# A change to a kernel

A Trainium2 kernel in raw Bass. Each change is traced through the code before it is run; then its result is given, and at the end why.

## The inputs

From the reference program:

~~~python
D_MODEL = 1024
BATCH = 1
SEQ = 1024
DEPTH = 1
GLA_HEADS = 4
GLA_DK = 64
GLA_DV = 128
GLA_RANK = 16
GLA_TAU = 16.0
GLA_CHUNK = 64
SGU_GROUPS = 4
SGU_DC = 128
SGU_CHUNK = 128
D_FF = 4 * D_MODEL
EPS = 1e-6
GLA_QK = GLA_HEADS * GLA_DK
GLA_V = GLA_HEADS * GLA_DV
SGU_W = SGU_GROUPS * SGU_DC
D_MIX = GLA_V + SGU_W
IN_SIZES = (GLA_QK, GLA_QK, GLA_V, GLA_V, GLA_RANK, GLA_RANK, SGU_W, SGU_W)
D_IN = GLA_QK * 2 + GLA_V * 2 + GLA_RANK * 2 + SGU_W * 2
SPLIT_POINTS = (GLA_QK, 2 * GLA_QK, 2 * GLA_QK + GLA_V, 2 * GLA_QK + 2 * GLA_V,
                2 * GLA_QK + 2 * GLA_V + GLA_RANK, 2 * GLA_QK + 2 * GLA_V + 2 * GLA_RANK,
                2 * GLA_QK + 2 * GLA_V + 2 * GLA_RANK + SGU_W)
_first_inputs = first_inputs
_narrow_inputs = first_inputs
D_MIX_2 = 2 * D_MODEL
D_SSM = D_MIX_2 // 2
SSM_HEAD_DIM = 64
SSM_HEADS = D_SSM // SSM_HEAD_DIM
SSM_GROUPS = 2
SSM_HEADS_PER_GROUP = SSM_HEADS // SSM_GROUPS
D_STATE = 128
D_CONV = 5
CHUNK = 128
def setup_inputs(seed=0):
    out = dict(first_inputs(seed))
    for name, value in second_inputs(seed + 1).items():
        if name != "x":
            out[name + "_2"] = value
    for name, value in third_inputs(seed + 2).items():
        if name != "x":
            out[name + "_3"] = value
    return out
def setup_inputs(seed=0):
    import zlib
    import numpy as np
    out = dict(_drawn_inputs(seed))
    spreads = {}
    factors = {}
    for name, (base, spread) in spreads.items():
        noise = np.random.default_rng([zlib.crc32(name.encode()), seed]).standard_normal(out[name].shape)
        drawn = base * np.exp(spread * noise) if base else spread * noise
        out[name] = __import__('jax').numpy.asarray(drawn.astype(out[name].dtype))
    for name, factor in factors.items():
        out[name] = (out[name] * factor).astype(out[name].dtype)
    return out
~~~

## The kernel

This version passes the check below. Parts that the changes do not touch are left out, as marked.

~~~python
import math
from contextlib import ExitStack
from itertools import chain, islice
import numpy as np
import concourse.bass as bass
from concourse import mybir
F32 = mybir.dt.float32
F32R = mybir.dt.float32r
I32 = mybir.dt.int32
ALU = mybir.AluOpType
ACT = mybir.ActivationFunctionType
AX = mybir.AxisListType
ADD, SUB, MUL, MAX, MIN = ALU.add, ALU.subtract, ALU.mult, ALU.max, ALU.min
ALPHA = 2.0 ** 0.25
S = 1024
NT = 8
class Table:
    def __init__(self, sems):
        self.sems, self.at, self.frees = sems, {}, {}
# ... lines 20 to 23 left out
    def inc(self, sem, *event, free=None):
        n = self.n[sem] = self.n.get(sem, 0) + 1
        self.at[event] = (self.sems[sem], n)
        if free is not None:
            self.freed_by.setdefault(free, []).append((self.sems[sem], n))
        return self.sems[sem], 1
    def now(self, sem, *event):
        self.at[event] = (self.sems[sem], self.n.get(sem, 0))
# ... lines 32 to 39 left out
    def also(self, sem, free):
        self.freed_by.setdefault(free, []).append(self.last(sem))
# ... lines 42 to 46 left out
        self.at[event] = (self.sems[sem], n)
# ... lines 48 to 57 left out
    def take(self, key, hold=False):
        for _ in self.tiles:
            self.i = (self.i + 1) % len(self.tiles)
            if self.i not in self.held:
                break
        else:
            raise RuntimeError("no buffer is free")
        if hold:
            self.held.add(self.i)
        return self.put(self.i, key)
# ... lines 68 to 72 left out
    def of(self, *key):
        return self.tiles[self.place.get(key, 0)]
# ... lines 75 to 81 left out
class Engine:
    def __init__(self, i, at, queue=None):
        self.i, self.at, self.queue, self.seen = i, at, queue, {}
    def wait_ge(self, sem, n):
        if n > self.seen.get(id(sem), 0):
            self.i.wait_ge(sem, n)
            self.seen[id(sem)] = n
    def take(self, ring, *key, hold=False):
        t = ring.take(key, hold)
        self.vacant(ring, *key)
        return t
# ... lines 93 to 95 left out
    def dma(self, out, in_, *event, free=None):
        sem = self.at.next_dma(self.queue)
        self.wait_ge(*self.at.last(sem))
        self.i.dma_start(out, in_).then_inc(*self.at.landed(sem, *event, free=free))
# ... lines 100 to 106 left out
        self.activation, self.copy, self.mul = i.activation, i.copy, i.mul
# ... lines 108 to 123 left out
def weave(*parts):
    live = [[g, n, 0] for g, n in parts]
    while live:
        x = min(live, key=lambda x: (x[2] + 0.5) / x[1])
        x[2] += 1
        try:
            next(x[0])
        except StopIteration:
            live.remove(x)
def steps(g):
    for _ in g:
        pass
# ... lines 136 to 143 left out
def mms(e, out, pairs, first=True, last=True):
    n, ins = len(pairs), None
    for j, (l, r) in enumerate(pairs):
        ins = e.matmul(out, l, r, start=(first and j == 0), stop=(last and j == n - 1), skip_group_check=True)
    return ins
def half(th):
    return slice(th * 512, th * 512 + 512)
# ... lines 151 to 155 left out
def program(nc, A, out, ctx):
# ... lines 157 to 161 left out
    YM = dram("ym_scratch", [2048, S], F32, kind="Internal").ap()
# ... lines 163 to 168 left out
    at = Table({k: ctx.enter_context(nc.semaphore(n)) for k, n in sems.items()})
# ... lines 170 to 177 left out
    ones = sbt(ctx, [128, 128])
# ... lines 179 to 183 left out
    PD = Ring([ctx.enter_context(nc.psum_tensor(f"pd{i}", [128, 512], F32)) for i in range(4)])
# ... lines 185 to 187 left out
    def ring(c, n, shape, dt=F32):
        r = Ring([sbt(c, shape, dt) for _ in range(n)])
        rings.append(r)
        return r
# ... lines 192 to 213 left out
    def pe_done(u):
        at.now("pe", "w_used", u.i)
# ... lines 216 to 224 left out
    def dve_unit(e):
# ... lines 226 to 233 left out
    def sp_unit(e):
# ... lines 235 to 241 left out
    def fm(e, u, m0, th, v, *key, hold=False):
        b = e.take(PD, *key, hold=hold)
        for k in range(8):
            e.wait_ge(*at["HTh", v, k, th])
            e.wait_ge(*at["HTl", v, k, th])
            ins = mms(e, b[:, :], three(u.h[:, k, m0:m0 + 128], u.l[:, k, m0:m0 + 128],
                                        HTh[:, k, half(th)], HTl[:, k, half(th)]), first=k == 0, last=k == 7)
        ins.then_inc(*at.inc("pe", *key))
    def tm(e, u, c0, n, tts, v, *key):
        b = e.take(PD, *key)
        for j, tt in enumerate(tts):
# ... lines 253 to 292 left out
    def pc(name, i=0):
        c = col[name] + i
        return PC[:, c:c + 1]
    ph = ExitStack()
# ... lines 297 to 342 left out
        e.tensor_scalar(pc("subln"), pc("subln"), 1.0 - LAM_INIT, None, MUL).then_inc(*at.inc("dve", "subln"))
# ... lines 344 to 348 left out
        for tt in range(NT):
# ... lines 350 to 352 left out
        for tt in range(NT):
# ... lines 354 to 361 left out
        for tt in range(th * 4, th * 4 + 4):
# ... lines 363 to 368 left out
    def dve_rstd(e, v, th):
        sl = slice(16 + th * 4, 20 + th * 4)
        e.wait_ge(*at["ss", v, th * 4 + 3])
        e.tensor_scalar(st[:, sl], ss[:, sl], 1.0 / 1024, 1e-6, MUL, ADD).then_inc(*at.inc("dve", "ms", v, th))
    def pool_rstd(e, v, th):
        sl = slice(16 + th * 4, 20 + th * 4)
# ... lines 375 to 410 left out
        for th in range(2):
# ... lines 412 to 414 left out
        for th in range(2):
            act_squares(e, X, v, th, ready)
        for th in range(2):
# ... lines 418 to 433 left out
        for tt in range(4):
            scaled(tt)
        dve_rstd(e, v, 1)
        for th in range(2):
# ... lines 438 to 499 left out
        for _ in range(n):
            turns(e)
    x_in = A["x"][0]
    ph = ExitStack()
# ... lines 504 to 506 left out
    ph = ExitStack()
# ... lines 508 to 541 left out
    G = [G0, vt0[:, :, :].rearrange("p (a t) c -> p a (t c)", a=2)]
# ... lines 543 to 585 left out
        for name, _ in FILL:
# ... lines 587 to 597 left out
        m, th = j % 2, j // 2
# ... lines 599 to 624 left out
        for name, _ in FILL:
# ... lines 626 to 639 left out
        for _ in FILL:
# ... lines 641 to 834 left out
    def dve_out(e, pt, s):
# ... lines 836 to 839 left out
        if s == 4:
            for hh in range(2):
                for th in range(2):
                    gs = G[pt][:, hh, half(th)]
# ... lines 844 to 875 left out
        for _ in range(n):
# ... lines 877 to 911 left out
        for th in range(2):
# ... lines 913 to 950 left out
    def dve_stage_gla(e):
# ... lines 952 to 975 left out
        def scale(gp, h):
# ... lines 977 to 1153 left out
    def dve_mlp(e):
# ... lines 1155 to 1175 left out
        def weighted(p):
            sl = slice(2 * p, 2 * p + 2)
# ... lines 1178 to 1188 left out
        def normed(p):
            sl = slice(2 * p, 2 * p + 2)
# ... lines 1191 to 1223 left out
        for tt in range(th * 4, th * 4 + 4):
# ... lines 1225 to 1235 left out
        for tt in pair(p):
            e.scalar_tensor_tensor(X[:, tt, :], X[:, tt, :], mean(tt), gr[:, :], op, MUL).then_inc(
                *at.inc("dve", "lnc", v, tt))
        for tt in pair(p):
# ... lines 1240 to 1244 left out
    ph = ExitStack()
# ... lines 1246 to 1275 left out
    def dense_ms(i):
        g, hf = i // 2, i % 2
        out_ = []
# ... lines 1279 to 1300 left out
    def pe_ssm_first(e):
        u = pe_unit(e, W2in, [(2560, 32)])
        cols, ms = dense_ms(0)[0]
        ud = pe_unit(e, W2in, cols)
        for th in range(2):
# ... lines 1306 to 1322 left out
        for tt in range(8):
# ... lines 1324 to 1339 left out
    def act_ssm_steps(e):
        a = e.take(Acc, "dtT", hold=True)
        for th in range(2):
# ... lines 1343 to 1349 left out
        e.activation(flat(wd), flat(wd), ACT.Exp, scale=-1.0).then_inc(*at.inc("act", "dtexp"))
        yield
        e.wait_ge(*at.last("act"))
        e.activation(flat(wd), flat(wd), ACT.Ln, bias=1.0).then_inc(*at.inc("act", "dtln"))
# ... lines 1354 to 1366 left out
        e.activation(ea[:, ::-1, 16:32], acs[:, :, 16:32], ACT.Exp).then_inc(*at.inc("act", "ea"))
    def dve_ssm_steps(e):
# ... lines 1369 to 1379 left out
        e.tensor_tensor(ddt[:, :, :], dt_[:, :, 0:16], dt_[:, :, 16:32], SUB).then_inc(*at.inc("dve", "ddt"))
# ... lines 1381 to 1389 left out
        e.tensor_tensor(flat(wd), b[:, 256:512], flat(acs), SUB).then_inc(*at.inc("dve", "wd0", free=("acs",)))
        e.wait_ge(*at["wd1"])
        e.tensor_tensor(flat(wd), flat(wd), flat(dt_), MUL).then_inc(*at.inc("dve", "wd"))
    def before_m(i, m):
        ms = [m_ for _, part in dense_ms(i) for m_ in part]
# ... lines 1395 to 1398 left out
    def pe_ssm_late(e, m):
        for th in range(2):
# ... lines 1401 to 1409 left out
            else:
# ... lines 1411 to 1414 left out
                for j in range(4):
                    sl = tile(th * 4 + j)
# ... lines 1417 to 1422 left out
        for cols, ms in dense_ms(i):
# ... lines 1424 to 1438 left out
    def act_ssm_late(e, i, m):
        CT, CB, Bt = BC[i // 2]
        for th in range(2):
            if m is None:
                pass
            elif m < 10:
# ... lines 1445 to 1447 left out
                e.copy(o, four(PB.of("xbcT", m, th))).then_inc(*at.inc("act", "xs", m, th, free=("xbcT", m, th)))
                if m < 8 and th == 1:
                    Acc.drop("xbc", m)
            else:
                e.wait_ge(*at["cb", i // 2, th])
                e.copy(CB[:, th * 4:th * 4 + 4, :], four(PB.of("cb", i // 2, th))).then_inc(
# ... lines 1454 to 1457 left out
    def act_ssm_dense(e, i):
        CT, CB, Bt = BC[i // 2]
        for _, ms in dense_ms(i):
            act_unit(e)
            for m in ms:
# ... lines 1463 to 1465 left out
                for th in range(2):
                    e.wait_ge(*at["xbc", m, th])
                    e.copy(pad2[:, 2 + th * 512:2 + th * 512 + 512], PD.of("xbc", m, th)[:, :]).then_inc(
# ... lines 1469 to 1473 left out
                e.activation(a[:, :], pad2[:, 0:S], ACT.Identity, scale=pc("cw2", m), bias=pc("cb2", m)).then_inc(
# ... lines 1475 to 1493 left out
    def dve_ssm_diag(e, g):
        for th in range(2):
            e.wait_ge(*at["CB", g, th])
        e.wait_ge(*at["dtsp"])
        for tt in range(NT):
# ... lines 1499 to 1503 left out
        e.wait_ge(*at["D"])
# ... lines 1505 to 1511 left out
        for _, ms in dense_ms(i):
# ... lines 1513 to 1528 left out
        for _, ms in dense_ms(i):
# ... lines 1530 to 1536 left out
    def pe_ssm_scan(e, i):
# ... lines 1538 to 1545 left out
        def states(n):
# ... lines 1547 to 1552 left out
            mms(e, b[:, 256:512], [(Bt[:, 7 - n, :], x[:, 1, :])]).then_inc(
# ... lines 1554 to 1565 left out
        for n in range(8):
# ... lines 1567 to 1572 left out
            if n:
# ... lines 1574 to 1576 left out
                mms(e, b[:, 256:512], [(CT[:, tile(7 - n)], St[n % 2][:, 256:512])]).then_inc(
# ... lines 1578 to 1583 left out
    def act_ssm_scan(e, i):
        def scaled(n):
            e.wait_ge(*at["strict"])
            e.wait_ge(*at["dA"])
            for r, tri, h0 in (("Rf", Uinc, 4 * i), ("Rb", Linc, 16 + 4 * i)):
                x = e.take(Er, r, i, n, hold=r == "Rf")
                for j in range(4):
                    e.mul(x[:, j, :], tri[:, :], dA[:, n, h0 + j:h0 + j + 1]).then_inc(*at.inc("act", r, i, n))
        def front(n):
            e.wait_ge(*at["seg", i, n])
            e.activation(Er.of("Rf", i, n)[:, :, :], four(PB.of("seg", i, n)), ACT.Exp).then_inc(
# ... lines 1595 to 1709 left out
    def pe_ssm_gate(e, i):
# ... lines 1711 to 1714 left out
        pe_done(u)
# ... lines 1716 to 1725 left out
    def dve_ssm_gate(e, i):
        dve_unit(e)
        for t4 in range(4):
            yield
    def sp_ssm_gate(e, i):
        sp_unit(e)
# ... lines 1732 to 1745 left out
    def act_ssm_out(e, g):
        for tt in range(8):
            e.wait_ge(*at["ymul", 2 * g + 1, tt // 4])
            e.wait_ge(*at.last("act"))
            e.activation(trs[:, :], y[:, tt, :], ACT.Square, accum_out=ss[:, tt:tt + 1]).then_inc(
                *at.inc("act", "yss", g, tt))
        yield from idle(4)
        for m in range(4):
            a = e.take(Acc, "yT", g, m)
            for th in range(2):
                e.wait_ge(*at["yT", g, m, th])
                e.mul(a[:, half(th)], PB.of("yT", g, m, th), pc("ssm_g", g * 4 + m)).then_inc(
# ... lines 1758 to 1778 left out
    def sp_ssm_out(e, g):
        yield from idle(4)
        for m in range(4):
            r = (g * 4 + m) * 128
            e.wait_ge(*at["yg", g, m, 1])
            e.dma(YM[r:r + 128, :], Acc.of("yT", g, m)[:, :], "ym2", g * 4 + m, free=("yT", g, m))
            yield
    def ssm_side(e, i, gate, dense, end):
        gated = gate(e, i)
        if i < 3:
            yield from dense(e, i + 1)
            yield from islice(gated, 2)
            yield from end(e, i + 1)
        yield from gated
    def ssm_stage(e, who, steps_, dense, end, scan, gate, out_, mul=None):
        weave((steps_(e), 32), (dense(e, 0), 32))
        steps(end(e, 0))
        for i in range(4):
# ... lines 1797 to 1799 left out
            weave((scan(e, i, ytok), 33), (side, [22, 38, 14, 4][i]))
            if mul:
                mul(e, i, ytok)
            if who:
                at.now(who, "ssm_end", i, who)
            if i % 2 == 1:
                side = ssm_side(e, 2, gate, dense, end) if i == 1 else iter(())
                weave((out_(e, i // 2), 10), (islice(side, 8), 8))
# ... lines 1808 to 1813 left out
    def act_stage_ssm(e):
        def mul(e, i, ytok):
            for n in range(2):
                Acc.drop("zg", i, n)
        ssm_stage(e, "act", act_ssm_steps, act_ssm_dense, act_ssm_dense_end,
                  lambda e, i, y_: act_ssm_scan(e, i), act_ssm_gate,
                  act_ssm_out, mul=mul)
    def dve_stage_ssm(e):
        dve_ssm_setup(e)
        ssm_stage(e, "dve", dve_ssm_steps, dve_ssm_dense, no(2), dve_ssm_scan, dve_ssm_gate, dve_ssm_out,
                  mul=dve_ssm_mul)
# ... lines 1825 to 1831 left out
    def sp_stage_ssm(e):
        sp_ssm_setup(e)
        def steps_(e):
            sp_unit(e)
            yield from idle(4)
        ssm_stage(e, None, steps_, sp_ssm_dense, no(2), no(33), sp_ssm_gate, sp_ssm_out)
    ph = ExitStack()
    WD = 1920
    bias = sbt(ph, [128, WD])
    QS = [sbt(ph, [128, S], F32R) for _ in range(2)]
    KS = [sbt(ph, [128, S], F32R) for _ in range(2)]
    KL = [sbt(ph, [128, S], F32R) for _ in range(2)]
# ... lines 1844 to 1850 stand in the diff
    LO, HI = slice(0, 64), slice(64, 128)
    def dve_att_setup(e):
        e.memset(epsc[:, :], 1e-5).then_inc(*at.inc("dve", "epsc"))
        e.memset(KL[0][HI, :].bitcast(F32), 0.0).then_inc(*at.inc("dve", "KL0"))
        e.memset(KL[1][LO, :].bitcast(F32), 0.0).then_inc(*at.inc("dve", "KL1"))
    def pool_att(e):
        e.iota(bias[:, :], pattern=[[-1, WD]], base=896, channel_multiplier=1,
# ... lines 1858 to 1937 stand in the diff
            for r in range(2):
                for ks in range(2):
                    e.wait_ge(*at["qkh", h, 1, ks])
                    e.wait_ge(*at["qkl", h, 1, ks])
            for r in range(2):
                e.wait_ge(*at[f"KL{r}"])
            e.wait_ge(*at["qkh", h, 0, tt // 4])
            e.wait_ge(*at["qkl", h, 0, tt // 4])
            for sh in range(2):
                for r in range(2):
                    if tt or h:
                        e.wait_ge(*at[("smax", h, tt - 1, r) if tt else ("smax", h - 1, 7, r)])
                    mms(e, PQt[r][:, half(sh)], [(QS[r][:, tile(tt)], KS[r][:, half(sh)]),
                                                 (QS[r][:, tile(tt)], KL[r][:, half(sh)])]).then_inc(
                        *at.inc("pe", "scores", h, tt, r))
        scores(0)
        yield
        scores(1)
        yield
        for tt in range(NT):
# ... lines 1958 to 1963 stand in the diff
                e.wait_ge(*at["diff", h, tt])
                s = SR.of("s", h, tt)
                transposed(e, b, [s[:, 0, tile(q2 * 4 + j)] for j in range(4)]).then_inc(*at.inc("pe", "wT", h, tt, q2))
            at.also("pe", ("s", h, tt))
            yield
            if tt % 4 == 3:
                th = tt // 4
                b = e.take(PD, "AV", h, th)
                for t in range(th * 4, th * 4 + 4):
                    for q2 in range(2):
                        e.wait_ge(*at["wTc", h, t, q2])
# ... lines 1975 to 1989 stand in the diff
                e.wait_ge(*at["smn", h, tt])
                e.activation(s[:, r, :], s[:, r, :], ACT.Exp, bias=x[:, 2 + r:3 + r],
                             accum_out=x[:, 4 + r:5 + r]).then_inc(*at.inc("act", "sexp", h, tt))
        def scaled(tt):
            s, x = SR.of("s", h, tt), sm.of("x", h, tt)
            e.wait_ge(*at["srec", h, tt])
            e.mul(s[:, 0, :], s[:, 0, :], x[:, 6:7]).then_inc(*at.inc("act", "p0", h, tt))
        scores(0)
        yield
        scaled(0)
        scores(1)
        yield
        for tt in range(NT):
            yield
            if tt < 7:
                scaled(tt + 1)
            if tt < 6:
                scores(tt + 2)
            yield
            e.wait_ge(*at["wT", h, tt, 0])
            if tt % 4 == 0 and (h or tt):
# ... lines 2011 to 2016 stand in the diff
                b = PD.of("AV", h, th)
# ... lines 2018 to 2043 stand in the diff
            e.tensor_scalar(x[:, 2:4], x[:, 0:2], -1.0, None, MUL).then_inc(*at.inc("dve", "smn", h, tt))
        def scaled(tt):
            x = sm.of("x", h, tt)
            e.wait_ge(*at["sexp", h, tt])
            e.reciprocal(x[:, 6:8], x[:, 4:6]).then_inc(*at.inc("dve", "srec", h, tt))
            e.wait_ge(*at["srec", h, tt])
            e.tensor_tensor(x[:, 5:6], x[:, 7:8], lam[:, 3:4], MUL).then_inc(*at.inc("dve", "slam", h, tt))
# ... lines 2051 to 2056 left out
        scores(0)
        yield
        scaled(0)
        scores(1)
        yield
        for tt in range(NT):
            mixed(tt)
            yield
            if tt < 7:
                scaled(tt + 1)
            if tt < 6:
                scores(tt + 2)
            yield
            e.wait_ge(*at["wT", h, tt, 1])
            if tt % 4 == 0 and (h or tt):
# ... lines 2072 to 2118 stand in the diff
            for _ in range(n):
# ... lines 2120 to 2134 stand in the diff
    lng, lnb = sbt(ph, [128, 1024]), sbt(ph, [128, 1024])
    BS2 = sbt(ph, [128, NT, 24])
    ph.close()
    def act_out2(e):
        act_fetch(e, stage2, YM[0:1024, :], "y2a", lambda k: [], lambda k: [])
        act_load_ht(e, stage2, "o2a", lambda k: ("y2a", k), ("stage", "att", "pe"))
        act_fetch(e, stage2, YM[1024:2048, :], "y2b", lambda k: [],
                  lambda k: [("HTh", "o2a", k, 0), ("HTl", "o2a", k, 0)])
# ... lines 2143 to 2147 left out
        def squares(p):
            for tt in pair(p):
                e.wait_ge(*at["ln2", tt])
                e.wait_ge(*at.last("act"))
                e.activation(PQt[0][:, :], X2[:, tt, :], ACT.Square, accum_out=ss[:, 16 + tt:17 + tt]).then_inc(
                    *at.inc("act", "ss", 3, tt))
        def scaled(p):
            for tt in pair(p):
# ... lines 2156 to 2158 left out
                e.mul(stage2[tt][:, :], X2[:, tt, :], st[:, 16 + tt:17 + tt]).then_inc(*at.inc("act", "xn", 3, tt))
# ... lines 2160 to 2168 left out
        at.also("act", ("sq", 3, 0, 0))
        at.also("act", ("sq", 3, 0, 1))
# ... lines 2171 to 2174 left out
    def dve_out2(e):
        dve_load_ht(e, stage2, "o2a", lambda k: ("y2a", k), ("stage", "att", "pe"))
# ... lines 2177 to 2198 left out
        def normed(p):
            dve_ln(e, X2, "ln2", p, lambda tt: mv[:, 2 * tt:2 * tt + 1], SUB, lng, lnb)
        def mean_square(p):
            sl = slice(16 + 2 * p, 18 + 2 * p)
            e.wait_ge(*at["ss", 3, 2 * p + 1])
            e.tensor_scalar(st[:, sl], ss[:, sl], 1.0 / 1024, 1e-6, MUL, ADD).then_inc(*at.inc("dve", "ms", 3, p))
        for n in range(3):
            dve_unit(e)
            for p in range(4):
                added(n, p)
        dve_unit(e)
# ... lines 2210 to 2220 left out
        dve_unit(e)
# ... lines 2222 to 2231 left out
    def pool_out2(e):
        def rstd(p):
            sl = slice(16 + 2 * p, 18 + 2 * p)
            e.wait_ge(*at["ms", 3, p])
            e.tensor_tensor(st[:, sl], st[:, sl], nhalf[:, 0:2], ALU.pow).then_inc(*at.inc("pool", "rstd", 3, p))
# ... lines 2237 to 2241 left out
    def sp_out2(e):
        sp_load_x(e, X2, XD, "x2")
        e.dma(lng[:, :], A["ln_g_2"][0].partition_broadcast(128), "lng")
        e.dma(lnb[:, :], A["ln_b_2"][0].partition_broadcast(128), "lnb")
        units_only(e, sp_unit, 8)
        sp_store_x(e, X2, XD, lambda tt: ("ln2", tt), "xd2")
    W3in = A["w_in_3"][0]
    ph = ExitStack()
    lb, lb1 = sbt(ph, [128, 8]), sbt(ph, [128, 8])
    Mi = sbt(ph, [128, 8, 128], I32)
    RB = [[sbt(ph, [128, S]) for _ in range(4)] + [sbt(ph, [128, NT, 128])] for _ in range(2)]
    vT = sbt(ph, [128, S])
    Dr_ = ring(ph, 3, [128, S])
    Zr = ring(ph, 3, [128, S])
    At = sbt(ph, [128, NT, 128])
    Sr = ring(ph, 2, [128, 128])
# ... lines 2258 to 2261 left out
    Pad = ring(ph, 1, [128, S + 30])
    Acc3 = ring(ph, 2, [128, S])
    Hs = ring(ph, 2, [128, 512])
    Zs = ring(ph, 1, [128, 512])
# ... lines 2266 to 2270 left out
    def taps(k, g):
        return pc("cw3a", 8 * k + g) if k < 16 else pc("cw3b", 8 * (k - 16) + g)
    def pe_conv_dense(e, g):
        u = pe_unit(e, W3in, [(g * 128, 128), (1024 + g * 128, 128)])
        for th in range(2):
            fm(e, u, 128, th, 3, "cglu", g, th)
# ... lines 2277 to 2288 left out
        for th in range(2):
# ... lines 2290 to 2295 left out
    def dve_conv_a(e, g):
        p = e.take(Pad, "cpad", g)
        e.wait_ge(*at["pad3"])
        for th in range(2):
# ... lines 2300 to 2307 left out
        for th in range(2):
            e.wait_ge(*at["cin", g, th])
        e.tensor_scalar(a[:, :], p[:, 0:S], taps(0, g), pc("cb3", g), MUL, ADD).then_inc(*at.inc("dve", "ctaps", g))
# ... lines 2311 to 2324 left out
    def pe_conv_tail(e, g):
        a = Acc3.of("cacc", g)
        for th in range(2):
            b = e.take(PB, "cmu", g, th)
            e.wait_ge(*at["ctaps", g])
            mms(e, b[:, :], [(ones[:, :], a[:, half(th)])]).then_inc(*at.inc("pe", "cmu", g, th))
        yield from idle(3)
        for th in range(2):
            b = e.take(PB, "cvar", g, th)
            e.wait_ge(*at["csq", g, th])
            mms(e, b[:, :], [(ones[:, :], Hs.of("csq", g, th)[:, :])]).then_inc(*at.inc("pe", "cvar", g, th))
        yield from idle(6)
    def dve_conv_tail(e, g):
        a = Acc3.of("cacc", g)
        yield
        for th in range(2):
            sl = half(th)
            e.wait_ge(*at["ctaps", g])
            e.wait_ge(*at["cmu", g, th])
            e.scalar_tensor_tensor(a[:, sl], PB.of("cmu", g, th), -1.0 / 128, a[:, sl], MUL, ADD).then_inc(
                *at.inc("dve", "ccen", g, th, free=("cmu", g, th)))
        yield from idle(4)
        for th in range(2):
            sl = half(th)
            e.wait_ge(*at["ccen", g, th])
            e.wait_ge(*at["crs", g, th])
            e.scalar_tensor_tensor(a[:, sl], a[:, sl], 1.0, Hs.of("csq", g, th)[:, :], MUL, MUL).then_inc(
                *at.inc("dve", "cnrm", g, th, free=("csq", g, th)))
        yield from idle(4)
    def act_conv_tail(e, g):
        a = Acc3.of("cacc", g)
        yield from idle(2)
        for th in range(2):
            s = e.take(Hs, "csq", g, th)
            e.wait_ge(*at["ccen", g, th])
            e.activation(s[:, :], a[:, half(th)], ACT.Square).then_inc(*at.inc("act", "csq", g, th))
# ... lines 2361 to 2363 left out
        for th in range(2):
            e.wait_ge(*at["cvar", g, th])
            e.activation(Hs.of("csq", g, th)[:, :], PB.of("cvar", g, th), ACT.Ln, scale=1.0 / 128,
                         bias=eps3[:, 0:1]).then_inc(*at.inc("act", "cln", g, th, free=("cvar", g, th)))
        for th in range(2):
            s = Hs.of("csq", g, th)
            e.wait_ge(*at["cln", g, th])
            e.activation(s[:, :], s[:, :], ACT.Exp, scale=-0.5).then_inc(*at.inc("act", "crs", g, th))
        yield
        yield
        for th in range(2):
            e.wait_ge(*at["cnrm", g, th])
        e.activation(a[:, :], a[:, :], ACT.Silu, scale=pc("cng", g), bias=pc("cnb", g)).then_inc(
# ... lines 2377 to 2386 left out
        for th in range(2):
# ... lines 2388 to 2392 left out
        for th in range(2):
# ... lines 2394 to 2400 left out
        for th in range(2):
# ... lines 2402 to 2422 left out
    def dve_mix_setup(e):
# ... lines 2424 to 2428 left out
        e.tensor_tensor(lb[:, :], l0, lb1[:, :], SUB).then_inc(*at.inc("dve", "lb0"))
        e.wait_ge(*at["lb0"])
        e.tensor_tensor(lb1[:, :], l1, lb1[:, :], SUB).then_inc(*at.inc("dve", "lb1"))
# ... lines 2432 to 2443 left out
    def act_mix_setup(e):
        e.wait_ge(*at["lb1"])
        e.activation(lb[:, :], lb[:, :], ACT.Exp).then_inc(*at.inc("act", "lbe0"))
        e.activation(lb1[:, :], lb1[:, :], ACT.Exp).then_inc(*at.inc("act", "lbe1"))
# ... lines 2448 to 2455 left out
        for th in range(2):
# ... lines 2457 to 2464 left out
        for th in range(2):
# ... lines 2466 to 2469 left out
    def act_rec_dense(e, h):
        qT_, kT_, bT, gT, vt_ = RB[h % 2]
# ... lines 2472 to 2475 left out
        for th in range(2):
            yield
            sl, b = half(th), PD.of("hf", h, th)
            e.wait_ge(*at["hf", h, th])
            e.activation(bT[:, sl], b[:, :], ACT.Sigmoid).then_inc(*at.inc("act", "hfs", h, th))
            e.activation(kT_[:, sl], b[:, :], ACT.Sigmoid, scale=-1.0).then_inc(
                *at.inc("act", "hks", h, th, free=("hf", h, th)))
        for th in range(2):
# ... lines 2484 to 2493 left out
        e.activation(vT[:, :], bT[:, :], ACT.Ln).then_inc(*at.inc("act", "hln", h))
        for th in range(2):
# ... lines 2496 to 2500 left out
            e.activation(gT[:, half(th)], PD.of("hg", h, th)[:, :], ACT.Silu).then_inc(
                *at.inc("act", "hgs", h, th, free=("hg", h, th)))
        for th in range(2):
# ... lines 2504 to 2506 left out
            e.copy(vT[:, half(th)], PD.of("hv", h, th)[:, :]).then_inc(*at.inc("act", "hvc", h, th, free=("hv", h, th)))
        yield
        for th in range(2):
            yield
            e.wait_ge(*at["hvT", h, th])
            e.copy(vt_[:, th * 4:th * 4 + 4, :], four(PD.of("hvT", h, th)[:, :])).then_inc(
                *at.inc("act", "hvt", h, th, free=("hvT", h, th)))
    def dve_rec_dense(e, h):
        q, k, bb_, gT, v = RB[h % 2]
        dve_unit(e)
        yield from idle(3)
        for th in range(2):
# ... lines 2519 to 2530 left out
        for tt in range(8):
# ... lines 2532 to 2549 left out
    def pe_rec(e, h):
        q, k, bb_, gT, v = RB[h % 2]
        def back(l):
            for th in range(2):
# ... lines 2554 to 2557 left out
                for j in range(4):
                    sl = tile(th * 4 + j)
# ... lines 2560 to 2568 left out
        for th in range(2):
# ... lines 2570 to 2578 left out
        for th in range(2):
# ... lines 2580 to 2602 left out
    def act_rec(e, h):
        q, k, bb_, gT, v = RB[h % 2]
        yield
        def front(l):
            e.wait_ge(*at["hd", h, l])
            e.activation(Dr_.of("d", h, l)[:, :], Dr_.of("d", h, l)[:, :], ACT.Exp).then_inc(
# ... lines 2609 to 2622 left out
        for th in range(2):
# ... lines 2624 to 2631 left out
        for th in range(2):
# ... lines 2633 to 2639 left out
    def pool_rec(e, h):
        q, k, bb_, gT, v = RB[h % 2]
# ... lines 2642 to 2657 left out
    def dve_rec(e, h):
        q, k, bb_, gT, v = RB[h % 2]
# ... lines 2660 to 2697 left out
        for th in range(2):
            yield
        Dr_.drop("kd", h)
        for th in range(2):
# ... lines 2702 to 2729 left out
    def dve_rec_out(e, h):
        gT = RB[h % 2][3]
# ... lines 2732 to 2741 left out
        for th in range(2):
            gs = gT[:, half(th)]
# ... lines 2744 to 2754 left out
        for th in range(2):
# ... lines 2756 to 2765 left out
    def mix_stage(e, who, conv, tail, side, dense, rec, out_, gate, masks=None):
# ... lines 2767 to 2807 left out
    ph = ExitStack()
# ... lines 2809 to 2871 left out
        for tt in range(NT):
            e.wait_ge(*at["out", tt])
    def pe_final(e):
# ... lines 2875 to 2879 left out
        for n in range(4):
# ... lines 2881 to 2885 left out
            for t4 in range(4):
# ... lines 2887 to 2890 left out
                for j in range(2):
                    sl = tile(2 * t4 + j)
# ... lines 2893 to 2914 left out
        for th in range(2):
            act_squares(e, X3, "f3", th, lambda tt: ("padd", 3, tt // 2))
    def dve_final(e):
        for k in range(2):
            for th in range(2):
                sl = half(th)
# ... lines 2921 to 3097 left out
    at.frees = at.freed_by
# ... lines 3099 to 3142 left out
~~~

## The check

Each version is built for the chip and then run in the instruction-level simulator with its race detector on. The run must end, and the outputs must be finite and agree with the reference within bounds. A version can fail by a data race, a semaphore race, a deadlock, NaN or inf, wrong values, a read of memory that it has not written, or a refusal by the build. The simulator fills memory that was never written with NaN and refuses most reads of bytes that still belong to an earlier tile. The race detector takes semaphore waits and drains, with what follows from them, as order. Queue order serves between TensorE's matmuls and transposes, except in the row-tile case below; on another engine it does not order a compute instruction's write after an earlier compute instruction's read, whatever the distance. It also counts as data races, when nothing orders them, two engines on one PSUM bank and 32-partition quadrant, reads included; two matmuls from different row tiles of one tiling mode into one bank and quadrant; and two Pool instructions in which different Q7 cores both read or both write the same 16 partitions, the cores being counted from each operand's start partition. A wait on an engine's compute instruction covers its earlier compute instructions. Most reads of SBUF or PSUM bytes last written under another tensor's name are refused, padding included.

## Change 1, to the kernel above

~~~diff
--- before.py
+++ after.py
@@ -1844,7 +1844,7 @@
     AB = [[sbt(ph, [128, S]), sbt(ph, [128, NT, 128])] for _ in range(2)]
     SR = ring(ph, 3, [128, 2, S])
     WT = sbt(ph, [128, 8, 512])
-    tmp = ring(ph, 2, [128, 512])
+    tmp = ring(ph, 4, [128, 512])
     sm = ring(ph, 4, [128, 8])
     epsc = sbt(ph, [128, 1])
     ph.close()
@@ -1858,80 +1858,137 @@
                allow_small_or_imprecise_dtypes=True).then_inc(*at.inc("pool", "dist"))
     def act_att_setup(e):
         e.wait_ge(*at["dist"])
-        e.activation(bias[:, :], bias[:, :], ACT.Abs).then_inc(*at.inc("act", "bias", -1))
+        e.activation(bias[:, :], bias[:, :], ACT.Abs).then_inc(*at.inc("act", "abs_dist"))
+        e.wait_ge(*at["abs_dist"])
+        e.mul(bias[:, :], bias[:, :], -1.0).then_inc(*at.inc("act", "bias"))
     def pe_att_vg(e, h):
         u = pe_unit(e, W2in, [(4640 + h * 128, 128), (5664 + h * 128, 128)])
         for th in range(2):
             fm(e, u, 0, th, 2, "av", h, th)
             yield
+        for th in range(2):
             b = e.take(PD, "avT", h, th)
             e.wait_ge(*at["avc", h, th])
             transposed(e, b, [tmp.of("avc", h, th)[:, tile(j)] for j in range(4)]).then_inc(
                 *at.inc("pe", "avT", h, th, free=("avc", h, th)))
-            yield
-        for th in range(2):
             fm(e, u, 128, th, 2, "ag", h, th)
-            yield
-        pe_done(u)
+            if th == 1:
+                pe_done(u)
+            yield
+            yield
     def act_att_vg(e, h):
         gT, vt_ = AB[h % 2]
         act_unit(e)
+        yield
         for th in range(2):
             vT = e.take(tmp, "avc", h, th)
             e.wait_ge(*at["av", h, th])
             e.copy(vT[:, :], PD.of("av", h, th)[:, :]).then_inc(*at.inc("act", "avc", h, th, free=("av", h, th)))
-            yield
+            if th == 0:
+                yield
+        for th in range(2):
             e.wait_ge(*at["avT", h, th])
             if h >= 2:
                 e.wait_ge(*at["AV", h - 2, 1])
             e.copy(vt_[:, th * 4:th * 4 + 4, :], four(PD.of("avT", h, th)[:, :])).then_inc(
                 *at.inc("act", "avt", h, th, free=("avT", h, th)))
             yield
-        for th in range(2):
             e.wait_ge(*at["ag", h, th])
             if h >= 2:
                 e.wait_ge(*at["ya", h - 2, 0])
                 e.wait_ge(*at["ya", h - 2, 1])
             e.activation(gT[:, half(th)], PD.of("ag", h, th)[:, :], ACT.Silu).then_inc(
                 *at.inc("act", "agt", h, th, free=("ag", h, th)))
-            yield
+            if th == 0:
+                yield
+    QK4 = [(1, 0), (1, 1), (0, 0), (0, 1)]
     def pe_att_qk(e, h):
         u = pe_unit(e, W2in, [(2592 + h * 128, 128), (3616 + h * 128, 128)])
-        for m in (1, 0):
-            for th in range(2):
-                fm(e, u, m * 128, th, 2, "aqk", h, m, th)
-                yield
-        pe_done(u)
+        for m, th in QK4:
+            fm(e, u, m * 128, th, 2, "aqk", h, m, th)
+            if (m, th) == QK4[3]:
+                pe_done(u)
+            yield
     def act_att_qk(e, h):
+        def out_(m, th):
+            sl, b = half(th), PD.of("aqk", h, m, th)
+            e.wait_ge(*at["aqk", h, m, th])
+            if h:
+                e.wait_ge(*at["scores", h - 1, 7, 1])
+            if m == 0:
+                e.mul(QS[0][LO, sl], b[LO, :], 2.0 ** (h - 2)).then_inc(*at.inc("act", "qk0", h, m, th))
+                e.mul(QS[1][HI, sl], b[HI, :], 2.0 ** (h - 2)).then_inc(*at.inc("act", "qkh", h, m, th))
+            else:
+                e.copy(KS[0][LO, sl], b[LO, :]).then_inc(*at.inc("act", "qk0", h, m, th))
+                e.copy(KS[1][HI, sl], b[HI, :]).then_inc(*at.inc("act", "qkh", h, m, th))
+                e.copy(KS[0][HI, sl], b[LO, :]).then_inc(*at.inc("act", "kc", h, th))
+                e.copy(KS[1][LO, sl], b[HI, :]).then_inc(*at.inc("act", "qkh", h, m, th))
+            at.also("act", ("aqk", h, m, th))
         act_unit(e)
-        for m in (1, 0):
-            for th in range(2):
-                sl, b = half(th), PD.of("aqk", h, m, th)
-                e.wait_ge(*at["aqk", h, m, th])
-                if h:
-                    e.wait_ge(*at["scores", h - 1, 7, 1])
-                D = QS if m == 0 else KS
-                e.copy(D[0][LO, sl], b[LO, :]).then_inc(*at.inc("act", "qk0", h, m, th))
-                e.copy(D[1][HI, sl], b[HI, :]).then_inc(*at.inc("act", "qkh", h, m, th))
-                if m == 1:
-                    e.copy(D[0][HI, sl], b[LO, :]).then_inc(*at.inc("act", "kc", h, th))
-                    e.copy(D[1][LO, sl], b[HI, :]).then_inc(*at.inc("act", "qkh", h, m, th))
-                at.also("act", ("aqk", h, m, th))
+        yield
+        for i in range(4):
+            out_(*QK4[i])
+            if i < 3:
                 yield
     def dve_att_qk(e, h):
+        def out_(m, th):
+            sl, b = half(th), PD.of("aqk", h, m, th)
+            e.wait_ge(*at["qkh", h, m, th])
+            if h:
+                e.wait_ge(*at["scores", h - 1, 7, 1])
+            if m == 0:
+                e.scalar_tensor_tensor(QS[0][HI, sl], b[LO, :], 2.0 ** (h - 2), QS[0][LO, sl].bitcast(F32), MUL,
+                                       SUB).then_inc(*at.inc("dve", "ql0", h, m, th))
+                e.scalar_tensor_tensor(QS[1][LO, sl], b[HI, :], 2.0 ** (h - 2), QS[1][HI, sl].bitcast(F32), MUL,
+                                       SUB).then_inc(*at.inc("dve", "qkl", h, m, th, free=("aqk", h, m, th)))
+            else:
+                e.tensor_tensor(KL[0][LO, sl], b[LO, :], KS[0][LO, sl].bitcast(F32), SUB).then_inc(
+                    *at.inc("dve", "ql0", h, m, th))
+                e.tensor_tensor(KL[1][HI, sl], b[HI, :], KS[1][HI, sl].bitcast(F32), SUB).then_inc(
+                    *at.inc("dve", "qkl", h, m, th, free=("aqk", h, m, th)))
         dve_unit(e)
-        for m in (1, 0):
-            for th in range(2):
-                sl, b = half(th), PD.of("aqk", h, m, th)
-                D = QS if m == 0 else KS
-                L0, L1 = (D[0][HI, sl], D[1][LO, sl]) if m == 0 else (KL[0][LO, sl], KL[1][HI, sl])
-                e.wait_ge(*at["qkh", h, m, th])
-                if h:
-                    e.wait_ge(*at["scores", h - 1, 7, 1])
-                e.tensor_tensor(L0, b[LO, :], D[0][LO, sl].bitcast(F32), SUB).then_inc(*at.inc("dve", "ql0", h, m, th))
-                e.tensor_tensor(L1, b[HI, :], D[1][HI, sl].bitcast(F32), SUB).then_inc(
-                    *at.inc("dve", "qkl", h, m, th, free=("aqk", h, m, th)))
+        yield
+        for i in range(4):
+            out_(*QK4[i])
+            if i < 3:
                 yield
+    def owed(h, tt):
+        return (h, 0) if tt >= 4 else (h - 1, 1)
+    def pe_att_ms(e, h, tt):
+        h, th = owed(h, tt)
+        if h >= 0:
+            b = e.take(PD, "oms", h, th)
+            e.wait_ge(*at["osq", h, th])
+            mms(e, b[:, :], [(ones[:, :], tmp.of("osq", h, th)[:, :])]).then_inc(*at.inc("pe", "oms", h, th))
+    def act_att_ms(e, h, tt):
+        h, th = owed(h, tt)
+        if h >= 0:
+            q = tmp.of("osq", h, th)
+            e.wait_ge(*at["oms", h, th])
+            e.wait_ge(*at["epsc"])
+            e.activation(q[:, :], PD.of("oms", h, th)[:, :], ACT.Ln, scale=1.0 / 128, bias=epsc[:, 0:1]).then_inc(
+                *at.inc("act", "oln", h, th, free=("oms", h, th)))
+            e.wait_ge(*at["oln", h, th])
+            e.activation(q[:, :], q[:, :], ACT.Exp, scale=-0.5).then_inc(*at.inc("act", "ors", h, th))
+    def dve_att_ms(e, h, tt):
+        h, th = owed(h, tt)
+        if h >= 0:
+            gs = AB[h % 2][0][:, half(th)]
+            e.wait_ge(*at["o", h, th])
+            e.wait_ge(*at["agt", h, 0])
+            e.wait_ge(*at["agt", h, 1])
+            e.scalar_tensor_tensor(gs, tmp.of("o", h, th)[:, :], pc("subln"), gs, MUL, MUL).then_inc(
+                *at.inc("dve", "og", h, th, free=("o", h, th)))
+            e.wait_ge(*at["og", h, th])
+            e.wait_ge(*at["ors", h, th])
+            e.tensor_tensor(gs, gs, tmp.of("osq", h, th)[:, :], MUL).then_inc(
+                *at.inc("dve", "oy", h, th, free=("osq", h, th)))
+    def sp_att_ms(e, h, tt):
+        h, th = owed(h, tt)
+        if h >= 0:
+            r = (8 + h) * 128
+            e.wait_ge(*at["oy", h, th])
+            e.dma(YM[r:r + 128, half(th)], AB[h % 2][0][:, half(th)], "ya", h, th)
     def pe_att(e, h):
         gT, vt_ = AB[h % 2]
         def scores(tt):
@@ -1958,6 +2015,8 @@
             yield
             if tt < 6:
                 scores(tt + 2)
+            if tt in (0, 4):
+                pe_att_ms(e, h, tt)
             yield
             for q2 in range(2):
                 b = e.take(PD, "wT", h, tt, q2)
@@ -1975,15 +2034,8 @@
                 e.wait_ge(*at["avt", h, 0])
                 e.wait_ge(*at["avt", h, 1])
                 mms(e, b[:, :], [(vt_[:, j, :], WT[:, j, :]) for j in range(8)]).then_inc(*at.inc("pe", "AV", h, th))
-                b = e.take(PD, "oms", h, th)
-                e.wait_ge(*at["osq", h, th])
-                mms(e, b[:, :], [(ones[:, :], tmp.of("osq", h, th)[:, :])]).then_inc(*at.inc("pe", "oms", h, th))
                 yield
     def act_att(e, h):
-        e.wait_ge(*at["bias", h - 1])
-        if h:
-            e.wait_ge(*at["smax", h - 1, 7, 1])
-        e.mul(bias[:, :], bias[:, :], -4.0 if h == 0 else 0.5).then_inc(*at.inc("act", "bias", h))
         def scores(tt):
             s, x = SR.of("s", h, tt), sm.of("x", h, tt)
             for r in range(2):
@@ -2011,6 +2063,8 @@
                 e.wait_ge(*at["AV", h if tt else h - 1, 0 if tt else 1])
             e.copy(WT[:, 0:4, tile(tt % 4)], four(PD.of("wT", h, tt, 0)[:, :])).then_inc(
                 *at.inc("act", "wTc", h, tt, 0, free=("wT", h, tt, 0)))
+            if tt in (0, 4):
+                act_att_ms(e, h, tt)
             yield
             if tt % 4 == 3:
                 th = tt // 4
@@ -2018,26 +2072,19 @@
                 o = e.take(tmp, "o", h, th)
                 q = e.take(tmp, "osq", h, th)
                 e.wait_ge(*at["AV", h, th])
-                e.copy(o[:, :], b[:, :]).then_inc(*at.inc("act", "o", h, th))
-                e.activation(q[:, :], b[:, :], ACT.Square).then_inc(*at.inc("act", "osq", h, th, free=("AV", h, th)))
-                e.wait_ge(*at["oms", h, th])
-                e.wait_ge(*at["epsc"])
-                e.activation(q[:, :], PD.of("oms", h, th)[:, :], ACT.Ln, scale=1.0 / 128,
-                             bias=epsc[:, 0:1]).then_inc(
-                    *at.inc("act", "oln", h, th, free=("oms", h, th)))
-                e.wait_ge(*at["oln", h, th])
-                e.activation(q[:, :], q[:, :], ACT.Exp, scale=-0.5).then_inc(*at.inc("act", "ors", h, th))
+                e.activation(q[:, :], b[:, :], ACT.Square).then_inc(*at.inc("act", "osq", h, th))
+                e.copy(o[:, :], b[:, :]).then_inc(*at.inc("act", "o", h, th, free=("AV", h, th)))
                 yield
     def dve_att(e, h):
         gT, vt_ = AB[h % 2]
         def scores(tt):
             s = e.take(SR, "s", h, tt)
             x = e.take(sm, "x", h, tt)
-            e.wait_ge(*at["bias", h])
+            e.wait_ge(*at["bias"])
             for r in range(2):
                 e.wait_ge(*at["scores", h, tt, r])
                 e.tensor_tensor_reduce(out=s[:, r, :], in0=PQt[r][:, :],
-                                       in1=bias[:, 896 - 128 * tt:896 - 128 * tt + 1024], scale=0.125, scalar=-3.0e38,
+                                       in1=bias[:, 896 - 128 * tt:896 - 128 * tt + 1024], scale=2.0 ** -(h + 1), scalar=-3.0e38,
                                        op0=ADD, op1=MAX, accum_out=x[:, r:r + 1]).then_inc(
                     *at.inc("dve", "smax", h, tt, r))
             e.wait_ge(*at["smax", h, tt, 1])
@@ -2072,47 +2119,36 @@
                 e.wait_ge(*at["AV", h if tt else h - 1, 0 if tt else 1])
             e.tensor_copy(WT[:, 4:8, tile(tt % 4)], four(PD.of("wT", h, tt, 1)[:, :])).then_inc(
                 *at.inc("dve", "wTc", h, tt, 1, free=("wT", h, tt, 1)))
+            if tt in (1, 5):
+                dve_att_ms(e, h, tt)
             yield
             if tt % 4 == 3:
-                th = tt // 4
-                gs = gT[:, half(th)]
-                e.wait_ge(*at["o", h, th])
-                e.wait_ge(*at["agt", h, 0])
-                e.wait_ge(*at["agt", h, 1])
-                e.scalar_tensor_tensor(gs, tmp.of("o", h, th)[:, :], pc("subln"), gs, MUL, MUL).then_inc(
-                    *at.inc("dve", "og", h, th, free=("o", h, th)))
-                e.wait_ge(*at["og", h, th])
-                e.wait_ge(*at["ors", h, th])
-                e.tensor_tensor(gs, gs, tmp.of("osq", h, th)[:, :], MUL).then_inc(
-                    *at.inc("dve", "oy", h, th, free=("osq", h, th)))
                 yield
     def sp_att(e, h):
-        gT = AB[h % 2][0]
         yield
         yield
         for tt in range(NT):
             yield
             yield
+            if tt in (1, 5):
+                sp_att_ms(e, h, tt)
             yield
             if tt % 4 == 3:
-                th = tt // 4
-                r = (8 + h) * 128
-                e.wait_ge(*at["oy", h, th])
-                e.dma(YM[r:r + 128, half(th)], gT[:, half(th)], "ya", h, th)
                 yield
-    def att_stage(e, att, vg, qk):
-        steps(vg(e, 0))
+    def att_stage(e, att, vg, qk, ms):
+        d = vg(e, 0)
+        steps(d)
         steps(qk(e, 0))
         for h in range(8):
+            a = att(e, h)
             if h < 7:
-                a = att(e, h)
                 d = vg(e, h + 1)
-                next(a)
-                next(d)
-                weave((islice(a, 18), 18), (d, 5))
+                for who in "dada" "aaaaad" "aad" "aaaad" "ad" "aaaaa":
+                    next(a if who == "a" else d, None)
                 weave((a, 9), (qk(e, h + 1), 4))
             else:
-                steps(att(e, h))
+                steps(a)
+        ms(e, 8, 0)
     def turn_then(turns, n):
         def g(e, h):
             turns(e)
@@ -2120,15 +2156,15 @@
                 yield
         return g
     def pe_stage_att(e):
-        att_stage(e, pe_att, pe_att_vg, pe_att_qk)
+        att_stage(e, pe_att, pe_att_vg, pe_att_qk, pe_att_ms)
     def act_stage_att(e):
         act_att_setup(e)
-        att_stage(e, act_att, act_att_vg, act_att_qk)
+        att_stage(e, act_att, act_att_vg, act_att_qk, act_att_ms)
     def dve_stage_att(e):
         dve_att_setup(e)
-        att_stage(e, dve_att, turn_then(dve_unit, 6), dve_att_qk)
+        att_stage(e, dve_att, turn_then(dve_unit, 6), dve_att_qk, dve_att_ms)
     def sp_stage_att(e):
-        att_stage(e, sp_att, turn_then(sp_unit, 6), turn_then(sp_unit, 4))
+        att_stage(e, sp_att, turn_then(sp_unit, 6), turn_then(sp_unit, 4), sp_att_ms)
     ph = ExitStack()
     X2 = sbt(ph, [128, NT, 1024])
     stage2 = [sbt(ph, [128, S]) for _ in range(8)]
~~~

### Trace

1. Hunks, in order.
 - `tmp` goes from 2 to 4 slots of [128,512] F32, 4 KiB more per partition.
 - `act_att_setup`: `bias` becomes -|d| once; event `("bias",)` replaces `("bias", h)`.
 - `pe_att_vg`/`act_att_vg`: new order of av, avT, ag and new yields; `pe_done` comes earlier.
 - `act_att_qk`/`dve_att_qk`: Q is scaled by `2.0 ** (h - 2)`; the unit call is followed by a yield.
 - New `owed` and four `*_att_ms`: the norm of a half head (PD `oms`, `tmp` `o`/`osq`, `gT`, DMA `ya`) runs later.
 - `act_att`: no per-head bias multiply; Square precedes the copy. `dve_att`: `scale=2.0 ** -(h + 1)`.
 - `att_stage`: a fixed a/d string, then `ms(e, 8, 0)`.

2. Arithmetic. Before, the h=0 bias is -4|d| with scale 0.125, giving qk/8 - |d|/2. Now (qk·0.25 - |d|)·0.5 is the same. At h=7, (32qk - |d|)/256 = qk/8 - |d|/256; before, -4·0.5^7·0.125 = -1/256. In `dve_att_qk` the low part is `b * 2^(h-2) - QS[hi]`, where QS hi was written by `e.mul` with the same factor. A power of two leaves the rounding split unchanged. K is unscaled in both its parts. The values agree.

3. Setup ordering. Is the in-place `e.mul(bias...)` ordered after Abs? `e.wait_ge(*at["abs_dist"])` stands between. DVE waits `at["bias"]`, counted on the later instruction. The removed `smax` wait protected a rewrite of `bias` that no longer exists.

4. Operands. `scalar_tensor_tensor` takes one PSUM input (`b[LO, :]`) and one SBUF input, and the Trainium skill's PSUM page allows at most one PSUM tensor input on VectorE. The output is SBUF. ACT and DVE both read the `aqk` bank, but DVE first waits `qkh`, whose last increment follows every ACT read for that (m, th), including the K case where the key is written twice. No bank conflict there.

5. Generator lengths. Every `att` gives 2 + 8·3 + 2 = 28 yields, called a1..a28. The string holds 2+5+2+4+1+5 = 19 a and 6 d; the weave runs the remaining 9. The order is d1 a1 d2 a2 a3–a7 d3 a8 a9 d4 a10–a13 d5 a14 d6 a15–a19. PE: d1 av0, d2 av1, d3 avT0+ag0, d4 empty, d5 avT1+ag1+`pe_done`, d6 empty. ACT: d1 unit, d2 avc0, d3 avc1 and avt0, d4 silu0, d5 avt1, d6 silu1 and end. Does anything remain unrun after six d? PE has nothing left, ACT ends in d6, and `turn_then(...,6)` has only idle yields.
 The weave gives a20 q1 a21 a22 q2 a23 a24 a25 q3 a26 a27 q4 a28, then the end of a, then q5. ACT and DVE use q1 for the unit and q2..q5 for `out_`, so the last `out_` falls in q5 and does run.

6. PD slots (4), relative, head 0. vg(0) takes 0,1,2,3,0,1 and qk(0) takes 2,3,0,1. Then av(1,0)=2, av(1,1)=3, wT(0,0)=0,1. At d3 avT=2 needs avc(1,0), ACT d2; ag=3 needs avc(1,1). ACT does avc1 at the start of d3, before its wait on avT, so there is no cycle. wT(0,1)=0,1; wT(0,2)=2,3 needs avt0 (d3) and silu0 (d4). avT1=0, ag1=1, wT(0,3)=2,3, AV=0 after ACT d5, oms=1 after ACT d6, wT(0,4)=2,3. q1=0 after AV; wT(0,5)=1,2 where oms is freed at ACT a18; q2=3; wT(0,6)=0,1 where q1's bank is freed by `out_` in q2; q3=2; wT(0,7)=3,0; q4=1; AV(0,1)=2 after q4's `out_`.
 Head 1: av=3,0; oms(0,1)=1 needs `aqk(1,0,1)`, freed in q5 of ACT and DVE, before d1. wT(1,0)=2,3 needs AV(0,1), a28, and av(2,0), d2. avT(2,0)=0 now needs av(2,1), freed by avc1 at the start of ACT d3, again before ACT waits on avT. ag=1 needs oms, ACT a5. A full head takes 30, so later heads rotate by 2. Head 7 has no d or q: oms(6,1) replaces wT(6,7,0), and wT(7,0) replaces wT(6,7,1) and aqk(7,0,1), all freed by then. No circular wait appears.

7. `tmp` slots, all taken by ACT. avc(0,·)=0,1; avc(1,·)=2,3; o,osq(0,0)=0,1; o,osq(0,1)=2,3. Head 1: avc(2,0)=0 and avc(2,1)=1 need `og`/`oy` (0,0), DVE a21 of head 0. o,osq(1,0) at a15 reuse 2,3, freed by DVE a8 of head 1. o,osq(1,1) at a28 reuse 0,1, freed by avT at PE d3/d5. In head 7, a28 reuses the slots of (6,1), freed at DVE a8. With the old 2 slots, delaying the norm would have stalled; with 4 it does not.

8. Deferred norm. Could Ln overwrite `osq` while PE reads it? `act_att_ms` waits `oms` first, and Exp waits `oln`. DVE waits `o`, both `agt`, `og` and `ors`. AV's release moved to the copy, after Square on ACT; a wait on an engine's compute instruction covers its earlier compute instructions.

9. `gT` reuse looked the most dangerous. In head h, `dve_att_ms` at a8 writes AB[(h-1)%2][0], and ACT d4 writes that buffer for head h+1. `act_att_vg` with h+1 ≥ 2 waits `("ya", h-1, 0)` and `("ya", h-1, 1)`, so DVE's writes and the DMA read both finish first. Does that wait hang? ya(h-1,1) is issued at SP a8 after DVE a8, which needs PE a8 and ACT a5; ACT reaches d4 only after its a8 and a9, and PE a8 follows d3, satisfied by ACT d3. It is met.

10. `vt_` is still guarded by `at["AV", h - 2, 1]`. QS/KS writes still wait `scores(h-1,7,1)`, issued at PE a20 before q1. `pe_done` only moved earlier, still after the last fm of its unit, so weight buffers are released correctly.

11. Tail. `owed(8,0)` is (7,1), so the last half is normed and stored after head 7. The last operations are oms on PE, `ors` on ACT, `oy` on DVE and `ya` on SP, as before the change. The waits that order the later reading of YM lie partly in omitted lines; the tail they see is unaltered.

12. Space. Visible attention tiles come to about 96 KiB with the extra 4; the shared tiles are left out, so no total can be formed.

13. Weighing. No fault was found in values, slots, steps or hand-offs. The riskiest access is ACT's Silu into `gT` against the delayed norm and DMA, closed by `e.wait_ge(*at["ya", h - 2, 1])`. Residual doubt lies in the unseen space total and stage hand-over. The forecast is that the version should pass.

Verdict before the run: it passes the check (chance of passing: 83 in 100).

### Result

The version passed the check. It also gave the right result on a Trainium2 chip.

## Why change 1 passed

A near version deadlocked:

~~~text
DeadlockException: Deadlock detected!
simulate(): machine quiescent with 29 timeline(s) still parked — deadlock:
  core 0 I-23554: parked on SemWait { wait: SyncWait { sync_type: semaphore, id: 100, ant_name: Some("s_product_in_psum"), wait_mode: sem_ge_imm, wait_value: Some(747), wait_reg: None }, receive_overhead_ns: 7 }
  core 0 I-28337: parked on SemWait { wait: SyncWait { sync_type: semaphore, id: 100, ant_name: Some("s_product_in_psum"), wait_mode: sem_ge_imm, wait_value: Some(746), wait_reg: None }, receive_overhead_ns: 8 }
[cut]
~~~

From that version to this one:

~~~diff
--- before.py
+++ after.py
@@ -1876,4 +1876,5 @@
                 pe_done(u)
             yield
+            yield
     def act_att_vg(e, h):
         gT, vt_ = AB[h % 2]
@@ -1884,5 +1885,6 @@
             e.wait_ge(*at["av", h, th])
             e.copy(vT[:, :], PD.of("av", h, th)[:, :]).then_inc(*at.inc("act", "avc", h, th, free=("av", h, th)))
-            yield
+            if th == 0:
+                yield
         for th in range(2):
             e.wait_ge(*at["avT", h, th])
@@ -1891,4 +1893,5 @@
             e.copy(vt_[:, th * 4:th * 4 + 4, :], four(PD.of("avT", h, th)[:, :])).then_inc(
                 *at.inc("act", "avt", h, th, free=("avT", h, th)))
+            yield
             e.wait_ge(*at["ag", h, th])
             if h >= 2:
@@ -2141,8 +2144,6 @@
             if h < 7:
                 d = vg(e, h + 1)
-                for _ in range(2):
-                    next(d)
-                    next(a)
-                weave((islice(a, 17), 17), (d, 2))
+                for who in "dada" "aaaaad" "aad" "aaaad" "ad" "aaaaa":
+                    next(a if who == "a" else d, None)
                 weave((a, 9), (qk(e, h + 1), 4))
             else:
@@ -2162,7 +2163,7 @@
     def dve_stage_att(e):
         dve_att_setup(e)
-        att_stage(e, dve_att, turn_then(dve_unit, 4), dve_att_qk, dve_att_ms)
+        att_stage(e, dve_att, turn_then(dve_unit, 6), dve_att_qk, dve_att_ms)
     def sp_stage_att(e):
-        att_stage(e, sp_att, turn_then(sp_unit, 4), turn_then(sp_unit, 4), sp_att_ms)
+        att_stage(e, sp_att, turn_then(sp_unit, 6), turn_then(sp_unit, 4), sp_att_ms)
     ph = ExitStack()
     X2 = sbt(ph, [128, NT, 1024])
~~~

The tightest place is the four-slot `PD` ring while head h+1's v and gate products interleave with head h.

In this version PE takes bank 2 for `avT(1,0)` and bank 3 for `ag(1,0)` at d3, relative to head 0's first slot. `wT(0,1)` uses 0,1, and `wT(0,2)`, at a11, needs 2,3 again. ACT copies `avT` in d3, before a8, and runs Silu in d4, before a10. Both banks are therefore free before ACT reaches its own wait on `at["wT", h, tt, 0]` at a11. The line that fixes this is `for who in "dada" "aaaaad" "aad" "aaaad" "ad" "aaaaa":`, together with the yields that place `avt` in ACT's d3.

In the near version, `weave((islice(a, 17), 17), (d, 2))` gives a3–a6, d3, a7–a15, d4, a16–a19. With a yield after both `avc` copies, ACT's d3 held only `avc(1,1)`, and `avt` and Silu came in d4, after a15. PE at a11 waits for bank 2, which that d4 frees. ACT at a11 waits for `wT(0,2,0)`, which PE cannot issue.

The two parked waits on `s_product_in_psum`, 746 and 747, are likely ACT's and DVE's waits for the two `wT` products of one tile; the message names neither. The rule, a slot reused only after its release, comes from the code.

The trace in hindsight. The forecast was right. Step 5's segment order and step 6's "wT(0,2)=2,3 needs avt0 (d3) and silu0 (d4)" decided it: the same count with the near version's weave puts those releases after a15 and closes the cycle. Steps 11 and 12 rested partly on left-out lines. The pass settles step 12's space doubt and, for the simulator, step 11's hand-over of `YM`; the separate chip run gave the right result.

To carry over. When producers on several engines are re-interleaved over a small PSUM ring, write out each engine's order segment by segment and check that every bank's release comes, on its own engine, before that engine waits for the product that reuses the bank.
